# A change to a kernel

A Trainium2 kernel in Tile for eight cores. Each change is traced through the code before it is run; then its result is given, and at the end why.

## The inputs

From the reference program:

~~~python
D_MODEL = 1024
BATCH = 1
SEQ = 512
DEPTH = 1
SB_HEADS = 8
SB_HEAD_DIM = 64
SB_BLOCK = 128
DN_HEADS = 4
DN_KEY_DIM = 128
DN_VALUE_DIM = 128
DN_CONV = 4
DN_CHUNK = 64
D_FF = 2816
N_MOD = 9
EPS = 1e-6
SB_W = SB_HEADS * SB_HEAD_DIM
DN_QK_W = DN_HEADS * DN_KEY_DIM
DN_V_W = DN_HEADS * DN_VALUE_DIM
IN_SPLITS = (SB_W, SB_W, SB_W, DN_QK_W, DN_QK_W, DN_V_W, DN_V_W, DN_HEADS, DN_HEADS, D_MODEL, D_MODEL)
IN_WIDTH = 3 * SB_W + 2 * DN_QK_W + 2 * DN_V_W + 2 * DN_HEADS + 2 * D_MODEL
kernel_name = "hybrid_stickbreak_gdn_macaron_adaln"
_drawn_inputs = setup_float32
def setup_float32(seed: int = 0) -> dict:
    key = jax.random.key(0)
    ks = jax.random.split(key, 24)
    nrm = lambda k, shape, fan_in: jax.random.normal(k, shape, jnp.float32) * (fan_in ** -0.5)
    gain = lambda k, shape: 1.0 + 0.02 * jax.random.normal(k, shape, jnp.float32)
    dt = jnp.exp(jax.random.uniform(ks[14], (DEPTH, DN_HEADS), jnp.float32, np.log(1e-3), np.log(1e-1)))
    return {
        "x": jax.random.normal(ks[0], (BATCH, SEQ, D_MODEL), jnp.float32),
        "c": jax.random.normal(ks[1], (BATCH, D_MODEL), jnp.float32),
        "w_ada": nrm(ks[2], (DEPTH, D_MODEL, N_MOD * D_MODEL), D_MODEL),
        "b_ada": 0.02 * jax.random.normal(ks[3], (DEPTH, N_MOD * D_MODEL), jnp.float32),
        "g_ffn1": gain(ks[4], (DEPTH, D_MODEL)),
        "w_ffn1_in": nrm(ks[5], (DEPTH, D_MODEL, 2 * D_FF), D_MODEL),
        "w_ffn1_out": nrm(ks[6], (DEPTH, D_FF, D_MODEL), D_FF),
        "g_mix": gain(ks[7], (DEPTH, D_MODEL)),
        "w_in": nrm(ks[8], (DEPTH, D_MODEL, IN_WIDTH), D_MODEL),
        "g_q_sb": gain(ks[9], (DEPTH, SB_HEAD_DIM)),
        "g_k_sb": gain(ks[10], (DEPTH, SB_HEAD_DIM)),
        "w_conv": nrm(ks[11], (DEPTH, DN_CONV, 2 * DN_QK_W + DN_V_W), DN_CONV),
        "a_log": jnp.log(jax.random.uniform(ks[12], (DEPTH, DN_HEADS), jnp.float32, 1.0, 16.0)),
        "dt_bias": dt + jnp.log(-jnp.expm1(-dt)),
        "g_dn_out": gain(ks[13], (DEPTH, DN_VALUE_DIM)),
        "w_up_sb": nrm(ks[15], (DEPTH, SB_W, D_MODEL), SB_W),
        "w_up_dn": nrm(ks[16], (DEPTH, DN_V_W, D_MODEL), DN_V_W),
        "w_out": nrm(ks[17], (DEPTH, D_MODEL, D_MODEL), D_MODEL),
        "g_ffn2": gain(ks[18], (DEPTH, D_MODEL)),
        "w_ffn2_in": nrm(ks[19], (DEPTH, D_MODEL, 2 * D_FF), D_MODEL),
        "w_ffn2_out": nrm(ks[20], (DEPTH, D_FF, D_MODEL), D_FF),
    }
def setup_float32(seed=0):
    import zlib
    import numpy as np
    out = dict(_drawn_inputs(seed))
    spreads = {}
    factors = {'g_ffn1': 6.603,
     'g_mix': 5.443,
     'g_q_sb': 32.003,
     'g_k_sb': 32.314,
     'g_dn_out': 24.198,
     'g_ffn2': 21.437}
    for name, (base, spread) in spreads.items():
        noise = np.random.default_rng([zlib.crc32(name.encode()), seed]).standard_normal(out[name].shape)
        drawn = base * np.exp(spread * noise) if base else spread * noise
        out[name] = __import__('jax').numpy.asarray(drawn.astype(out[name].dtype))
    for name, factor in factors.items():
        out[name] = (out[name] * factor).astype(out[name].dtype)
    return out
def setup_inputs():
    return {k: jnp.asarray(v).astype(jnp.bfloat16) for k, v in setup_float32(0).items()}
~~~

## The kernel

This version passes the check below. Parts that the changes do not touch are left out, as marked.

~~~python
import numpy as np
import ml_dtypes
import concourse.bass as bass
import concourse.tile as tile
from concourse import mybir
bf = mybir.dt.bfloat16
f32 = mybir.dt.float32
AF = mybir.ActivationFunctionType
ALU = mybir.AluOpType
ACT_E = mybir.EngineType.Activation
SP_E = mybir.EngineType.SP
G8 = [list(range(8))]
EPS = 1e-6
FK = [(0, 128), (128, 128), (256, 96)]
def input_shard_spec():
    ax = ("core_a", "core_b", "hbm")
    return {
        "w_ffn1_out": (None, ax, None),
        "w_ada": (None, ax, None),
        "c": (None, ax),
    }
BANKS = dict(
    pma=[0], pmb=[4], tp=[1, 2, 3, 4], rp=[5], pB=[7], rp2=[4], hp=[4], pab=[0, 5, 6, 1], pa=[2], pb=[3],
    po=[0, 5, 6, 1, 2, 3, 0, 5], pr=[6, 1], pq=[4], pf=[2, 3, 6], wps=[5], wpt=[1],
    pba=[1], pk0=[0], pk1=[4], pk2=[5], pqk=[7], pvz=[6], pgb=[2], pgc=[1], pc=[3], pss=[1], pkk=[4],
    pD0=[1], pD1=[4], pP=[2, 0], ptk=[7], pkq=[5], ptv=[3], pqn=[3], pks=[7], prr=[5], pvt=[3],
    zp=[7, 6, 0], lp=[6, 7, 0], pY=[2, 1], pM=[4], pE=[2], pS=[1], pO=[3], pf_=[4], pys=[2],
    pus=[6, 0], pud=[4, 2], pw=[7, 3], po3=[7, 4, 0], pws=[4, 6])
def _consts():
    i = np.arange(128)
    ident = np.eye(128)
    incl = (i[:, None] <= i[None, :]) * 1.0
    ut = (i[:, None] > i[None, :]) * 1.0
    blk = ((i[:, None] // 64) == (i[None, :] // 64)) * 1.0
    sel = np.zeros((128, 128))
    sel[64 + np.arange(64), np.arange(64)] = 1.0
    nmask = np.where(i[:, None] < i[None, :], 0.0, -1e30)
    lv = []
    for b in (1, 2, 4, 8, 16, 32, 64):
        jb, ib = i[:, None] // b, i[None, :] // b
        lv.append(-1.0 * ((jb % 2 == 0) & (ib == jb + 1)))
    arr = np.concatenate([ident, incl, ut, blk, sel, nmask] + lv + [ident] * 4 + [-ident], axis=1)
    return arr.astype(ml_dtypes.bfloat16), incl.astype(np.float32)
def kernel(tc, ins, outs):
    nc = tc.nc
    V, S, P, T = nc.vector, nc.scalar, nc.gpsimd, nc.tensor
    out = outs[0]
    cb_np, cf_np = _consts()
    cb_d = nc.inline_tensor(cb_np, name="cst_b")
    cf_d = nc.inline_tensor(cf_np, name="cst_f")
    with tc.sbuf_pool(name="sb", bufs=1) as pool, tc.psum_pool(name="ps", bufs=1) as pp, \
            tc.manual_schedule(engines={ACT_E, SP_E, mybir.EngineType.PE, mybir.EngineType.DVE}):
        def st(shape, dt, name, tag=None):
            return pool.tile(shape, dt, name=name, tag=tag or name)
        uses = {}
        def ps(shape, dt, name):
            seq = BANKS[name]
            uses[name] = uses.get(name, -1) + 1
            return pp.tile(shape, dt, name=name, tag="b%d" % seq[uses[name] % len(seq)])
        def mm(o, l, r, a, z, skip=False):
            T.matmul(o, lhsT=l, rhs=r, start=a, stop=z, skip_group_check=skip)
        def keep_warm(rhs, n, name="wps"):
            wps = ps([128, 512], f32, name)
            for _ in range(n):
                mm(wps[:, 0:rhs.shape[1]], rhs[:, 0:128], rhs, True, True)
        def after(load, trig):
            tc.add_manual_dep(load.ins, trig.ins.name,
                              mybir.DependencyInfo(mybir.DependencyClass.Sync, mybir.DependencyReason.DATA),
                              reason="load yields the DMA queues to the exchange")
        D = nc.sync.dma_start
        S.preload_act_table_set("natural_log_exp_and_others")
        ccol = st([128, 1], bf, "ccol")
        D(out=ccol[:], in_=ins["c"].rearrange("o p -> p o"))
        wa = st([128, 9216], bf, "wa", "t_wa")
        D(out=wa[:, 0:2048], in_=ins["w_ada"][0][:, 0:2048])
        cb = st([128, cb_np.shape[1]], bf, "cb")
        ident = cb[:, 0:128]
        m_incl, m_ut, m_blk, m_sel, m_neg = (cb[:, 128 * k:128 * k + 128] for k in range(1, 6))
        lvm = [cb[:, 768 + 128 * k:896 + 128 * k] for k in range(7)]
        ident4 = cb[:, 768 + 896:768 + 896 + 512]
        nident = cb[:, 2176:2304]
        xt = st([128, 4, 1024], bf, "xt", "t_xt")
        xsrc = ins["x"][0].rearrange("(b p) d -> p b d", p=128)
        S.dma_start(out=cb[:, 0:128], in_=cb_d[:, 0:128])
        D(out=xt[:, 0], in_=xsrc[:, 0])
        S.dma_start(out=xt[:, 1], in_=xsrc[:, 1])
        D(out=xt[:, 2], in_=xsrc[:, 2])
        S.dma_start(out=xt[:, 3], in_=xsrc[:, 3])
        rows = st([96, 128], bf, "rows")
        rows2 = st([14, 128], bf, "rows2")
        for k, n in enumerate(("g_ffn1", "g_mix", "g_ffn2")):
            D(out=rows[8 * k:8 * k + 8], in_=ins[n][0].rearrange("(k p) -> k p", p=128))
        D(out=rows[24:96], in_=ins["b_ada"][0].rearrange("(k p) -> k p", p=128))
        pid = nc.sync.partition_id()
        h = pid // 2
        par = pid % 2
        oth = (1 - par) * 64
        w1 = st([128, 8, 2, 352], bf, "w1", "t_w")
        w1s = ins["w_ffn1_in"][0].rearrange("(k p) n -> p k n", p=128)
        w1o = st([128, 3, 1024], bf, "w1o", "t_wo")
        nhalf = st([128, 4], f32, "nhalf")
        phalf = st([128, 4], f32, "phalf")
        ones = st([128, 128], bf, "ones")
        onesf = st([128, 128], f32, "onesf")
        epst = st([128, 1], f32, "epst")
        one1 = st([128, 1], f32, "one1")
        epf = st([128, 1], f32, "epf")
        V.memset(ones[:], 1.0)
        V.memset(epst[:], EPS)
        V.memset(one1[:], 1.0)
        V.memset(onesf[:], 1.0)
        P.memset(phalf[:], 0.5)
        P.memset(epf[:], 16.0 * 128.0 * EPS * EPS)
        zeros = st([128, 512], bf, "zeros")
        P.memset(zeros[:], 0.0)
        cs = st([128, 4], f32, "cs")
        chl = st([128, 2], bf, "chl")
        S.activation(cs[:, 0:1], ccol[:], AF.Exp, scale=-1.0)
        V.tensor_scalar(cs[:, 1:2], cs[:, 0:1], 1.0, None, op0=ALU.add)
        V.reciprocal(cs[:, 2:3], cs[:, 1:2])
        V.tensor_tensor(cs[:, 3:4], cs[:, 2:3], ccol[:], op=ALU.mult)
        V.tensor_copy(chl[:, 0:1], cs[:, 3:4])
        V.tensor_tensor(chl[:, 1:2], cs[:, 3:4], chl[:, 0:1], op=ALU.subtract)
        def ada(b0, b1, name):
            nb = b1 - b0
            pm = ps([128, nb, 2], f32, "pm" + name)
            for b in range(nb):
                mm(pm[:, b], wa[:, 128 * (b0 + b):128 * (b0 + b) + 128], chl[:], True, True)
            mine = st([128, nb], f32, "mm" + name)
            V.tensor_reduce(mine[:], pm[:], axis=mybir.AxisListType.X, op=ALU.add)
            every = st([128, 8, nb], f32, "me" + name)
            with tc.collective(replica_groups=G8, shared_outs=[every[:]], sems=1) as cc:
                inc = cc.remote_dma_broadcast_einops(every[:], mine[:], remote_sem=cc.sems[0],
                                                     repeat="R p f -> S p R f")
                cc.wait_inc(cc.sems[0], inc, acquire=[every[:]])
                trig = cc.last_trigger
            return every, trig
        def ada_sum(every, nb, name):
            red = st([128, nb], f32, "mr" + name)
            V.tensor_reduce(red[:], every[:].rearrange("p r b -> p b r"), axis=mybir.AxisListType.X, op=ALU.add)
            return red
        ev0, trig_a = ada(0, 16, "a")
        for q in range(4):
            for ab in (0, 1):
                dl = D(out=w1[:, 2 * q:2 * q + 2, ab],
                       in_=w1s[:, 2 * q:2 * q + 2, bass.ds(pid * 352 + 2816 * ab, 352)])
                if q == 0 and ab == 0:
                    after(dl, trig_a)
        D(out=w1o[:, 0:2], in_=ins["w_ffn1_out"][0][0:256].rearrange("(k p) n -> p k n", p=128))
        D(out=w1o[0:96, 2], in_=ins["w_ffn1_out"][0][256:352])
        D(out=wa[:, 2048:9216], in_=ins["w_ada"][0][:, 2048:9216])
        D(out=cb[:, 128:], in_=cb_d[:, 128:])
# ... lines 153 to 172 left out
        wqk = st([128, 8, 128], bf, "wqk")
        wr = st([128, 8, 2, 128], bf, "wr")
        D(out=wba[:, :, 0:1], in_=wsrc[:, :, bass.ds(h + 3584, 1)])
        D(out=wba[:, :, 1:2], in_=wsrc[:, :, bass.ds(h + 3588, 1)])
# ... lines 177 to 183 left out
        def sqv(b, o, n, col):
            V.scalar_tensor_tensor(junk[:, 1, o:o + n], xt[:, b, o:o + n], 1.0, xt[:, b, o:o + n],
                                   op0=ALU.mult, op1=ALU.mult, accum_out=ss[:, col:col + 1])
        def gains(red, b0, jsh, jsc, gofs, name):
            g = st([128, 8], f32, "g" + name)
            t = st([128, 16], f32, "gt_" + name)
            V.tensor_tensor(t[:, 0:8], red[:, 8 * jsc - b0:8 * jsc - b0 + 8], vecs[:, 24 + 8 * jsc:32 + 8 * jsc], op=ALU.add)
            V.scalar_tensor_tensor(g[:], t[:, 0:8], 1.0, vecs[:, gofs:gofs + 8], op0=ALU.add, op1=ALU.mult)
            V.tensor_tensor(t[:, 8:16], red[:, 8 * jsh - b0:8 * jsh - b0 + 8], vecs[:, 24 + 8 * jsh:32 + 8 * jsh], op=ALU.add)
            return g, t[:, 8:16]
        S.activation(junk[:, 0], xt[:, 0], AF.Square, accum_out=ss[:, 0:1])
# ... lines 195 to 197 left out
        sqv(2, 512, 512, 4)
        V.tensor_tensor(ss[:, 2:3], ss[:, 2:3], ss[:, 4:5], op=ALU.add)
        rp = ps([128, 128], bf, "rp")
        tps = []
# ... lines 202 to 216 left out
        def scale_x(k):
            if k % 2:
                S.activation(u1[:, k], tps[k // 2][:, k % 2], AF.Copy, scale=g1[:, k:k + 1])
            else:
                V.tensor_scalar(u1[:, k], tps[k // 2][:, k % 2], g1[:, k:k + 1], None, op0=ALU.mult)
        def split(v, name):
            t = st([128, 8, 2], bf, name)
            V.tensor_copy(t[:, :, 0], v)
            V.tensor_tensor(t[:, :, 1], v, t[:, :, 0], op=ALU.subtract)
            return t
        def shift_mm(w, sh, name):
            o = st([128, 3, 2], f32, name)
            pws = ps([128, 3, 2, 2], f32, "pws")
            for m, (c, wd) in enumerate(FK):
                for ab in (0, 1):
                    for k in range(8):
                        mm(pws[0:wd, m, ab], w[:, k, ab, c:c + wd], sh[:, k], k == 0, k == 7, True)
            V.tensor_reduce(o[:, 0:2], pws[:, 0:2], axis=mybir.AxisListType.X, op=ALU.add)
            V.tensor_reduce(o[0:96, 2], pws[0:96, 2], axis=mybir.AxisListType.X, op=ALU.add)
            return o
        for k in range(4):
            scale_x(k)
        rxh = st([128, 2, 4], bf, "rxh")
        V.tensor_copy(rxh[:, 0], rx[:])
        V.tensor_tensor(rxh[:, 1], rx[:], rxh[:, 0], op=ALU.subtract)
        dgx = st([128, 2, 4, 128], bf, "dgx", "t_ggb")
        for i in (0, 1):
# ... lines 244 to 249 left out
        def rb1():
            pB = ps([128, 512], f32, "pB")
            for i in (0, 1):
                mm(pB[:], ones[:], dgx[:, i].rearrange("p b t -> p (b t)"), i == 0, i == 1)
            S.copy(rB[:, 0:256], pB[:, 0:256])
            V.tensor_copy(rB[:, 256:512], pB[:, 256:512])
            S.preload_act_table_set("silu_and_others")
        def ffn(uk, win, wout, name, mid=None, late=None, gate=None):
            hid = st([128, 3, 512], bf, "hid" + name, "t_hid")
            sil = st([128, 3, 512], f32, "sil" + name, "t_sil")
            def act(m, w, pa, pb):
                t = st([128, 2, 512], f32, "tg%d" % m, "t_part%d" % (m % 2))
                V.tensor_tensor(t[0:w, 0], pa[0:w], rB[0:w], op=ALU.mult)
                S.activation(sil[0:w, m], t[0:w, 0], AF.Silu, bias=ws1[0:w, m, 0:1])
                V.tensor_tensor(t[0:w, 1], pb[0:w], rB[0:w], op=ALU.mult)
                V.scalar_tensor_tensor(hid[0:w, m], t[0:w, 1], ws1[0:w, m, 1:2], sil[0:w, m],
                                       op0=ALU.add, op1=ALU.mult)
            acc = [ps([128, 512], f32, "pab") for _ in range(4)]
            for k in range(8):
# ... lines 269 to 314 left out
        def bcn(ap, n=4):
            return ap.unsqueeze(2).to_broadcast([128, n, 64])
        def rsum(i, recvs, gate, hprev, hn):
            pr = ps([128, 4, 64], f32, "pr")
            for r in range(8):
                mm(pr[:], ident, recvs[i][:, r], r == 0, r == 7)
            if gate is None:
                V.tensor_tensor(hn[:, 4 * i:4 * i + 4], pr[:], hprev[:, 4 * i:4 * i + 4], op=ALU.add)
                return
            t = st([128, 4, 64], f32, "rt" + hn.name, "t_rt%d" % i)
            V.tensor_tensor(t[:], pr[:], bcn(gate[:, 4 * i:4 * i + 4]), op=ALU.mult)
            V.tensor_tensor(hn[:, 4 * i:4 * i + 4], t[:], hprev[:, 4 * i:4 * i + 4], op=ALU.add)
        def norm_gather(hn, g, s, name, produce):
            sq = st([128, 8, 64], bf, "sq" + name, "t_sq")
# ... lines 329 to 343 left out
            for i in (0, 1):
                sl = slice(4 * i, 4 * i + 4)
                V.tensor_tensor(hg[:, sl], hg[:, sl], rb[:].unsqueeze(1).to_broadcast([128, 4, 64]), op=ALU.mult)
                V.tensor_tensor(un[i][:], hg[:, sl], bcn(s[:, sl]), op=ALU.add)
            keep_warm(un[1][:].rearrange("p n t -> p (n t)"), 8)
            trig = None
            with tc.collective(replica_groups=G8, shared_outs=[ug[0][:], ug[1][:]], sems=2) as cc:
                for i in (0, 1):
# ... lines 352 to 355 left out
                    trig = cc.last_trigger
            return (lambda k: ug[k // 4][:, :, k % 4]), ug, trig
        h0 = st([128, 8, 64], f32, "h0")
        md = {}
        def gate_half(j):
            g = st([128, 8], f32, "gt%d" % j)
            V.tensor_tensor(g[:], md["r1"][:, 8 * j - 16:8 * j - 8], vecs[:, 24 + 8 * j:32 + 8 * j], op=ALU.add)
            V.tensor_scalar(g[:], g[:], 0.5, None, op0=ALU.mult)
            return g
        def late1():
            md["r1"] = ada_sum(md["ev"], 56, "b")
            md["gt1"] = gate_half(2)
            md["2"] = gains(md["r1"], 16, 3, 4, 8, "2")
        def mid1():
            md["ev"] = ada(16, 72, "b")[0]
        rc1, trg1 = ffn(lambda k: u1[:, k], w1, w1o, "1", mid=mid1, late=late1)
        dl = D(out=wkq[:, :, 2, 0:64], in_=wsrc[:, :, bass.ds(h * 128 + oth + 2560, 64)])
        after(dl, trg1[0])
# ... lines 374 to 380 left out
        T.transpose(rp2[:, 0:14], rows2[0:14, :], ident[0:14, 0:14])
        S.copy(vecs[:, 96:110], rp2[:, 0:14])
        hp = ps([128, 8, 64], bf, "hp")
        for k in range(8):
            T.transpose(hp[:, k], xo[:, 128 * k:128 * k + 128], ident[0:64, 0:64])
        S.copy(h0[:], hp[:])
        dg = st([128, 12, 128], bf, "dg")
        for k in range(12):
# ... lines 389 to 397 left out
        def prod1(i):
            rsum(i, rc1, md["gt1"], h0, h1)
            if i == 0:
                keep_warm(rc1[0][:].rearrange("p r n t -> p (r n t)")[:, 0:512], 3)
# ... lines 402 to 413 left out
        s3h = split(md["3"][1], "s3h")
        dl = D(out=wr[:, :, 0], in_=wsrc[:, :, bass.ds(pid * 128 + 3592, 128)])
        after(dl, trg2)
        D(out=wr[:, :, 1], in_=wsrc[:, :, bass.ds(pid * 128 + 4616, 128)])
        wup = st([128, 8, 1024], bf, "wup", "t_wa")
        D(out=wup[0:64], in_=ins["w_up_sb"][0].rearrange("(r p) n -> p r n", p=64))
# ... lines 420 to 425 left out
        w2o = {}
        def w2_load(name, tag, m, a, b):
            t = st([128, b - a, 1024], bf, name, tag)
            o, w = FK[m]
            for r in range(a, b):
                w2o[m, r] = t[0:w, r - a]
            return D(out=t[0:w], in_=w2os[o:o + w, a:b])
        for ab in (0, 1):
            D(out=w2[:, :, ab], in_=w2s[:, :, bass.ds(pid * 352 + 2816 * ab, 352)])
        def p3(t):
            return t.rearrange("p (r t) -> p r t", r=8)
        def c4(t):
            return t.rearrange("p (c t) -> p c t", c=4)
        def bc(a):
            return a.unsqueeze(2).to_broadcast([128, 4, 128])
        def stream(p, w):
            for k in range(8):
                mm(p3(p[:]), w[:, k], u2(k), k == 0, k == 7)
                yield
        def draw(it, n):
            for _ in range(n):
                next(it, None)
# ... lines 448 to 454 left out
        def ba_half(half):
            for tb in range(4):
                for q in (0, 1):
                    for k in range(4 * half, 4 * half + 4):
                        mm(pba[64 * q:64 * q + 64, tb], ug2[half][:, 2 * tb + q, k % 4], wba[:, k], False, k == 7, True)
        mm(pba[:].rearrange("p a b -> p (a b)"), zeros[:, 0:128], zeros[:, 0:8], True, False, True)
        ba_half(0)
        draw(sk, 4)
        draw(sq_, 4)
        ba_half(1)
        draw(sk, 4)
        draw(sq_, 4)
        aa = st([128, 4], f32, "aa")
        ab_ = st([128, 4], f32, "ab_")
        beta = st([128, 4], f32, "beta")
        gg = st([128, 4], f32, "gg")
        ggb = st([128, 4, 128], f32, "ggb", "t_ggb")
        V.tensor_scalar(aa[:], pba[:, :, 1], nea[:, 1:2], None, op0=ALU.add)
        S.activation(ab_[:], aa[:], AF.Abs)
        S.activation(ab_[:], ab_[:], AF.Exp, scale=-1.0)
# ... lines 475 to 477 left out
        V.tensor_copy(pads[0][:, 3:515], pkqv[0][:])
        V.scalar_tensor_tensor(gg[:], aa[:], 0.0, ab_[:], op0=ALU.max, op1=ALU.add)
        V.tensor_scalar(gg[:], gg[:], nea[:, 0:1], None, op0=ALU.mult)
        V.tensor_copy(ggb[:], bc(gg[:]))
        V.tensor_scalar(beta[:], beta[:], 1.0, None, op0=ALU.add)
        V.reciprocal(beta[:], beta[:])
        gc = st([128, 4], f32, "gc")
# ... lines 485 to 487 left out
        E_ = c4(mx[:, 0:512])
        ETS = c4(mx[:, 512:1024])
        LT = c4(mx[:, 1024:1536])
        AT = c4(mx[:, 1536:2048])
        RH = mx[:, 2048:3072].rearrange("p (c a t) -> p c a t", c=4, a=2)
        Y = mx[:, 3072:4096].rearrange("p (c a t) -> p c a t", c=4, a=2)
        egB = st([128, 4, 128], bf, "egB")
        egl = st([128, 4], f32, "egl")
        def conv_mm(i):
            pc = ps([128, 512], f32, "pc")
            def go():
                for j in range(4):
                    mm(pc[:], dg[:, 4 * i + j], pads[i][:, j:j + 512], j == 0, j == 3)
                    yield
            return pc, go()
        def conv_post(i, pc):
            th_ = st([128, 512], f32, "thc%d" % i, "t_thc%d" % (i % 2))
            S.activation(th_[:], pc[:], AF.Tanh, scale=0.5)
            return lambda: V.scalar_tensor_tensor(kqv[:, i], th_[:], 1.0, pc[:], op0=ALU.add, op1=ALU.mult)
        pc0, cv0 = conv_mm(0)
        draw(cv0, 4)
        pgc = ps([128, 4], f32, "pgc")
        mm(pgc[:], cf[:], gg[:], True, True)
        pgb = ps([128, 4, 128], f32, "pgb")
        for c in range(4):
            mm(pgb[:, c], ggb[:, c], cf[:], True, True)
        draw(sv, 4)
        S.copy(pads[1][:, 3:515], pkqv[1][:])
        conv_post(0, pc0)()
        V.tensor_tensor(kqs[:, 0], kqv[:, 0], kqv[:, 0], op=ALU.mult)
        V.tensor_copy(gc[:], pgc[:])
        for c in range(4):
            V.tensor_scalar(da[:, c], pgb[:, c], gc[:, c:c + 1], 0.0, op0=ALU.subtract, op1=ALU.min)
        S.activation(E_, da[:], AF.Exp)
        S.activation(egc[:], gc[:], AF.Exp)
# ... lines 523 to 529 left out
        for c in range(4):
            mm(pss[:, c:c + 1], kqs[:, 0, 128 * c:128 * c + 128], ones[:, 0:1], True, True)
        draw(svz, 5)
        sse = st([128, 4], f32, "sse")
        V.tensor_scalar(sse[:], pss[:], 4.0 * EPS, None, op0=ALU.add)
        Sj = st([128, 4], f32, "Sj")
        V.reciprocal(Sj[:], sse[:])
        V.tensor_tensor(Sj[:], Sj[:], beta[:], op=ALU.mult)
        V.tensor_tensor(ETS, E_, m_incl.unsqueeze(1).to_broadcast([128, 4, 128]), op=ALU.mult)
# ... lines 539 to 551 left out
        pc1, cv1 = conv_mm(1)
        draw(cv1, 4)
        sttq = conv_post(1, pc1)
        ptk = ps([128, 4, 128], bf, "ptk")
        for c in range(4):
            T.transpose(ptk[:, c], kqv[:, 0, 128 * c:128 * c + 128], ident)
        Kd = st([128, 4, 128], bf, "Kd")
        def rhk(c):
            S.activation(RH[:, c, 1], ptk[:, c], AF.Copy, scale=egc[:, c:c + 1])
            S.activation(Kd[:, c], ptk[:, c], AF.Copy, scale=kdf[:, c:c + 1])
        rhk(0)
        draw(sv, 2)
        pD = []
        Dsb = []
# ... lines 566 to 570 left out
            for c in (0, 1):
                mm(pD[g][:, 0, c], Nl[:, 0, 2 * g + c], ident, False, False, True)
                mm(pD[g][:, 1, c], ident, Nl[:, 0, 2 * g + c], False, False, True)
            dsb = st([128, 2, 2, 128], bf, "Dsb%d" % g)
            Dsb.append(dsb)
        V.tensor_copy(Dsb[0][:], pD[0][:])
        S.copy(Dsb[1][:], pD[1][:])
        draw(sv, 2)
        S.copy(pads[2][:, 3:515], pkqv[2][:])
        def halves(ap, l, e):
            return ap.rearrange("p (j e b) -> p j e b", e=2, b=1 << l)[:, :, e]
        def halves2(ap, l, e):
            return ap.rearrange("p c (j e b) -> p c j e b", e=2, b=1 << l)[:, :, :, e]
        pPg = [ps([128, 2, 64], f32, "pP") for _ in (0, 1)]
        def lv_p(g, l):
            for c in (0, 1):
                mm(pPg[g][:, c].rearrange("p (j b) -> p j b", b=1 << l), Nl[:, l, 2 * g + c],
                   halves(Dsb[g][:, 0, c], l, 0), True, True, True)
        def lv_z(g, l):
            V.tensor_copy(halves2(Pz[:, l - 1, 2 * g:2 * g + 2], l, 0),
                          pPg[g][:].rearrange("p c (j b) -> p c j b", b=1 << l))
        def lv_u(g, l):
            pz = Pz[:, l - 1, 2 * g:2 * g + 2]
            for c in (0, 1):
                if l < 6:
                    mm(halves(pD[g][:, 0, c], l, 0), Dsb[g][:, 1, c], halves(pz[:, c], l, 0), False, False, True)
                mm(halves(pD[g][:, 1, c], l, 1), pz[:, c], halves(Dsb[g][:, 1, c], l, 1), False, l == 6, True)
        def lv_c(g, l):
            for a in ((0, 1) if l < 6 else (1,)):
                V.tensor_copy(halves2(Dsb[g][:, a], l, a), halves2(pD[g][:, a], l, a))
        def level(l, fills=()):
            f = list(fills) + [None] * 4
            def fill(i):
                if f[i] is not None:
                    f[i]()
            lv_z(0, l)
            fill(0)
            lv_u(0, l)
            if l > 1:
                lv_c(1, l - 1)
            fill(1)
            lv_p(1, l)
            lv_c(0, l)
            fill(2)
            if l < 6:
                lv_p(0, l + 1)
            lv_z(1, l)
            fill(3)
            lv_u(1, l)
            if l == 6:
                lv_c(1, 6)
        def D_(*its):
            def go():
                for it, n in its:
                    draw(it, n)
            return go
        lv_p(0, 1)
        level(1, [D_((svz, 1)), D_((svz, 2)), sttq])
        for c in range(1, 4):
            rhk(c)
        pqk = ps([128, 512], f32, "pqk")
        sqk = stream(pqk, wqk)
        gz = st([128, 512], f32, "gz")
        S.preload_act_table_set("silu_and_others")
        S.activation(gz[64:128], pvz[64:128], AF.Silu)
        pc2, cv2 = conv_mm(2)
        level(2, [D_((cv2, 1)), D_((cv2, 2)), D_((cv2, 1), (sqk, 1)), D_((sqk, 2))])
        S.activation(kqv[:, 2], pc2[:], AF.Silu)
        S.preload_act_table_set("natural_log_exp_and_others")
        QgT = st([128, 512], bf, "QgT")
        P.tensor_tensor(QgT[:], kqv[:, 1], egB[:].rearrange("p c t -> p (c t)"), op=ALU.mult)
        w2_load("w2o2", "wkq", 1, 0, 3)
        level(3, [D_((sqk, 2)), D_((sqk, 2)), D_((sqk, 1))])
        qks = st([128, 512], bf, "qks")
        S.activation(qks[:], pqk[:], AF.Square)
        vT = st([64, 512], bf, "vT")
        S.copy(vT[:], pvz[0:64])
        pkq = ps([128, 4, 128], f32, "pkq")
        def kq_mm():
            for c in range(4):
                mm(pkq[:, c], kqv[:, 0, 128 * c:128 * c + 128], kqv[:, 1, 128 * c:128 * c + 128], True, True)
        def at():
            for c in range(4):
                S.activation(AT[:, c], pkq[:, c], AF.Copy, scale=Sj[:, c:c + 1])
            P.tensor_tensor(AT, AT, ETS, op=ALU.mult)
        pqn = ps([128, 512], f32, "pqn")
        rqk = st([128, 512], f32, "rqk", "t_ggb")
        def qn_mm():
            mm(pqn[:], m_blk, qks[:], True, True)
            S.activation(rqk[:], pqn[:], AF.Ln, scale=1.0 / 64, bias=epst[:])
            S.activation(rqk[:], rqk[:], AF.Exp, scale=-0.5)
        tv = {}
        def tv_mm():
            ptv = tv["p"] = ps([128, 4, 128], bf, "ptv")
            for c in range(4):
                T.transpose(ptv[:, c], kqv[:, 2, 128 * c:128 * c + 128], ident)
        level(4, [kq_mm, qn_mm, at, tv_mm])
        for c in range(4):
            S.activation(RH[:, c, 0], tv["p"][:, c], AF.Copy, scale=nk[:, c:c + 1])
        prr = ps([128, 512], f32, "prr")
        sr0 = stream(prr, wr[:, :, 0])
        qkn = st([128, 512], bf, "qkn")
        pks = ps([64, 512], f32, "pks")
        kn = st([64, 512], bf, "kn")
        def ks_mm():
            mm(pks[:], m_sel[:, 0:64], qkn[:], True, True)
            S.copy(kn[:], pks[:])
        banks = [[(3, 0), (1, 128)], [(2, 0)], [(0, 0)]]
        sbt = {}
        sbn = {}
        sbl = {}
        def sb_scores(bi):
            w = sum(512 - 128 * b for b, _ in banks[bi])
            zp = ps([128, w], f32, "zp")
            for b, o in banks[bi]:
                wb = 512 - 128 * b
                mm(zp[:, o:o + wb], kn[:, 128 * b:128 * b + 128], qkn[0:64, 128 * b:512], True, False, True)
                mm(zp[:, o:o + 128], ident, m_neg, False, True, True)
            ls = st([128, w], f32, "ls%d" % bi, "t_ls%d" % bi)
            rp_ = st([128, w], f32, "rp%d" % bi, "t_rp%d" % bi)
            sp_ = st([128, w], bf, "sp%d" % bi)
            nl_ = st([128, w], bf, "nl%d" % bi)
            S.activation(ls[:], zp[:], AF.Abs)
            S.activation(ls[:], ls[:], AF.Exp, scale=-1.0)
            S.activation(ls[:], ls[:], AF.Ln, bias=one1[:])
            S.activation(rp_[:], zp[:], AF.Relu)
            if bi < 2:
                P.tensor_tensor(sp_[:], rp_[:], ls[:], op=ALU.add)
            wt_ = st([128, w], bf, "wT%d" % bi)
            for b, o in banks[bi]:
                sbt[b] = (sp_, nl_, wt_, o)
            sbn[bi] = (sp_, nl_, zp, ls, rp_, wt_)
        def sb_nl(bi):
            sp_, nl_, zp, ls, rp_, _ = sbn[bi]
            if bi == 2:
                V.tensor_tensor(sp_[:], rp_[:], ls[:], op=ALU.add)
            V.scalar_tensor_tensor(nl_[:], zp[:], 0.0, ls[:], op0=ALU.min, op1=ALU.subtract)
        def sb_weights_mm(bi):
            w = sum(512 - 128 * b for b, _ in banks[bi])
            lp = ps([128, w], f32, "lp")
            for b, o in banks[bi]:
                wb = 512 - 128 * b
                sp_, nl_, wt_, _ = sbt[b]
                mm(lp[:, o:o + wb], nident, nl_[:, o:o + wb], True, False, True)
                mm(lp[:, o:o + wb], m_ut, sp_[:, o:o + wb], False, b == 3, True)
                for b2 in range(b + 1, 4):
                    s2_, _, _, o2 = sbt[b2]
                    mm(lp[:, o + 128 * (b2 - b):o + wb], ones[:], s2_[:, o2:o2 + 512 - 128 * b2], False, b2 == 3, True)
            sbl[bi] = lp
        def sb_weights_exp(bi):
            S.activation(sbn[bi][5][:], sbl[bi][:], AF.Exp, scale=-1.0)
        level(5, [D_((sr0, 1)),
                  lambda: (draw(sr0, 1), V.scalar_tensor_tensor(qkn[:], pqk[:], gqk[:, 0:1], rqk[:], op0=ALU.mult, op1=ALU.mult)),
                  lambda: (draw(sr0, 1), ks_mm()), D_((sr0, 1))])
        S.activation(kqs[:, 1], kqv[:, 1], AF.Square, scale=float(np.sqrt(4.0 * 16384.0 * EPS)))
        sb_scores(0)
        level(6, [D_((sr0, 1)), D_((sr0, 1)), None, D_((sr0, 1))])
        w2_load("w2o0", "t_u1", 0, 0, 4)
        sb_scores(1)
        draw(sr0, 1)
        rs = st([128, 8, 2, 64], bf, "rs", "t_recv1")
        pYs = []
        for g in (0, 1):
            pY = ps([128, 2, 2, 128], f32, "pY")
            for c in (0, 1):
                mm(pY[:, c].rearrange("p a d -> p (a d)"), Dsb[g][:, 1, c],
                   RH[:, 2 * g + c].rearrange("p a d -> p (a d)"), True, True)
            pYs.append(pY)
        draw(sr0, 8)
        S.copy(rs[:, :, 0], p3(prr[:]))
        sb_scores(2)
        prr = ps([128, 512], f32, "prr")
        sr1 = stream(prr, wr[:, :, 1])
        pM = ps([128, 2, 128], f32, "pM")
        MT = st([128, 2, 128], bf, "MT")
        Sts = [None]
        def y_copy(g, a):
            V.tensor_copy(Y[:, 2 * g:2 * g + 2, a], pYs[g][:, :, a])
        def mt(c):
            mm(pM[:, c - 1], Y[:, c, 1], Kd[:, c], True, True)
            V.scalar_tensor_tensor(MT[:, c - 1], ident, egl[:, c:c + 1], pM[:, c - 1], op0=ALU.mult, op1=ALU.subtract)
        def state(c):
            pS = ps([128, 128], f32, "pS")
            mm(pS[:], Kd[:, c], Y[:, c, 0], True, c == 0)
            if c:
                mm(pS[:], MT[:, c - 1], Sts[c][:], False, True)
            stt = st([128, 128], bf, "St%d" % (c + 1))
            V.tensor_copy(stt[:], pS[:])
            Sts.append(stt)
        y_copy(0, 1)
        y_copy(0, 0)
        y_copy(1, 1)
        y_copy(1, 0)
        mt(1)
        state(0)
        mt(2)
        pE = ps([128, 3, 128], f32, "pE")
        for c in range(3):
            mm(pE[:, c], Y[:, c + 1, 1], AT[:, c + 1], True, True)
        pvt = ps([128, 4, 64], bf, "pvt")
        for c in range(4):
            T.transpose(pvt[:, c], vT[:, 128 * c:128 * c + 128], ident[0:64, 0:64])
        draw(sr1, 2)
        state(1)
        draw(sr1, 2)
        QeT = st([128, 3, 128], bf, "QeT")
        V.tensor_tensor(QeT[:], QgT[:, 128:512].rearrange("p (c t) -> p c t", c=3), pE[:], op=ALU.subtract)
        vsb = st([128, 4, 64], bf, "vsb")
        V.tensor_copy(vsb[:], pvt[:])
        sb_nl(0)
        state(2)
        sb_nl(1)
        draw(sr1, 2)
        draw(sr1, 8)
        w2_load("w2o3", "wr", 1, 3, 5)
        S.copy(rs[:, :, 1], p3(prr[:]))
        pO = ps([128, 4, 128], f32, "pO")
        for c in range(4):
            mm(pO[:, c], Y[:, c, 0], AT[:, c], True, c == 0)
            if c:
                mm(pO[:, c], Sts[c][:], QeT[:, c - 1], False, True)
        pOf = pO[:].rearrange("p c t -> p (c t)")
        sb_weights_mm(1)
        sb_nl(2)
        sqo = st([128, 512], bf, "sqo")
        S.activation(sqo[:], pOf, AF.Square)
        V.scalar_tensor_tensor(gz[64:128], gz[64:128], gdn[64:128], pOf[64:128], op0=ALU.mult, op1=ALU.mult)
        sb_weights_exp(1)
        pf_ = ps([128, 512], f32, "pf_")
        mm(pf_[:], ones[:], kqs[:, 1], True, False)
        mm(pf_[:], ones[:], sqo[:], False, True)
        ff = st([128, 512], f32, "ff", "t_ff")
        S.activation(ff[64:128], pf_[64:128], AF.Ln, scale=1.0 / 128, bias=epf[64:128])
        S.activation(ff[64:128], ff[64:128], AF.Exp, scale=-0.5)
        sb_weights_mm(0)
        sb_weights_exp(0)
        sb_weights_mm(2)
        sb_weights_exp(2)
        yT = st([128, 512], bf, "yT")
        pys = ps([64, 512], f32, "pys")
        mm(pys[:], zeros[:, 0:64], zeros[:], True, False, True)
        for b in (2, 3, 1, 0):
            wb = 512 - 128 * b
            _, _, wt_, o = sbt[b]
            mm(pys[:, 128 * b:512], vsb[:, b], wt_[:, o:o + wb], False, b == 0, True)
        V.tensor_tensor(yT[64:128], gz[64:128], ff[64:128], op=ALU.mult)
        V.tensor_copy(yT[0:64, 0:256], pys[:, 0:256])
        S.copy(yT[0:64, 256:512], pys[:, 256:512])
        S.preload_act_table_set("silu_and_others")
        keep_warm(QgT[:], 3, "wpt")
        rrv = st([128, 8, 2, 64], bf, "rrv", "t_recv0")
        yr = st([128, 8, 64], bf, "yr")
        with tc.collective(replica_groups=G8, shared_outs=[rrv[:], yr[:]], sems=2) as cc:
            inc = cc.remote_dma_broadcast_einops(
                rrv[:].rearrange("p r n t -> p r (n t)"), rs[:].rearrange("p r n t -> p r (n t)"),
                remote_sem=cc.sems[0], rearrange="R p S f -> S p R f")
            cc.wait_inc(cc.sems[0], inc, acquire=[rrv[:]])
            inc = cc.remote_dma_broadcast_einops(
                yr[:], yT[:].rearrange("p (s t) -> p s t", s=8),
                remote_sem=cc.sems[1], rearrange="R p S f -> S p R f")
            cc.wait_inc(cc.sems[1], inc, acquire=[yr[:]])
            trig_y = cc.last_trigger
        after(w2_load("w2o1", "t_xt", 0, 4, 8), trig_y)
        pw = [ps([128, 4, 64], f32, "pw") for _ in (0, 1)]
        for p in pw:
            mm(p[:].rearrange("p n t -> p (n t)"), zeros[:, 0:128], zeros[:, 0:256], True, False, True)
        keep_warm(yT[:], 3, "wpt")
        th = st([128, 8, 2, 64], f32, "th", "t_sil")
        S.activation(th[:], rrv[:], AF.Tanh, scale=0.5)
        S.preload_act_table_set("natural_log_exp_and_others")
        m1 = st([128, 8, 64], f32, "m1", "t_part0")
        m2 = st([128, 8, 64], f32, "m2", "t_part1")
        mg = st([128, 8, 64], bf, "mg")
        for i in (0, 1):
            sl = slice(4 * i, 4 * i + 4)
            pus = ps([128, 4, 64], f32, "pus")
            pud = ps([128, 4, 64], f32, "pud")
            for n in range(4 * i, 4 * i + 4):
                for r in range(8):
                    mm(pus[:, n - 4 * i], wup[0:64, r, 128 * n:128 * n + 128], yr[0:64, r], r == 0, r == 7, True)
                    mm(pud[:, n - 4 * i], wup[64:128, r, 128 * n:128 * n + 128], yr[64:128, r], r == 0, r == 7, True)
            V.scalar_tensor_tensor(m1[:, sl], th[:, sl, 0], 1.0, pus[:], op0=ALU.add, op1=ALU.mult)
            V.scalar_tensor_tensor(m2[:, sl], th[:, sl, 1], 1.0, pud[:], op0=ALU.add, op1=ALU.mult)
            V.tensor_tensor(mg[:, sl], m1[:, sl], m2[:, sl], op=ALU.add)
        for i in (0, 1):
            for n in range(8):
                for k in range(4 * i, 4 * i + 4):
                    mm(pw[n // 4][:, n % 4], wo[:, k, 128 * n:128 * n + 128], mg[:, k], False, k == 7, True)
        h2 = st([128, 8, 64], f32, "h2")
        h2t = st([128, 8, 64], f32, "h2t", "da")
        g3 = md["3"][0]
        hb = [st([128, 4, 64], bf, "hb%d" % i, "t_un%d" % i) for i in (0, 1)]
        ug = [st([128, 8, 4, 64], bf, "ugu%d" % i, "t_ug%d" % i) for i in (0, 1)]
        sq3 = st([128, 8, 64], bf, "sq3", "t_sq")
        rbg = st([128, 8, 64], f32, "rbg", "t_hg")
        rb3 = st([128, 64], f32, "rb3", "t_rb")
        pq = ps([128, 64], f32, "pq")
        for i in (0, 1):
            sl = slice(4 * i, 4 * i + 4)
            V.tensor_tensor(h2t[:, sl], pw[i][:], bcn(gt2[:, sl]), op=ALU.mult)
            V.tensor_tensor(h2[:, sl], h2t[:, sl], h1[:, sl], op=ALU.add)
            V.tensor_tensor(hb[i][:], h2[:, sl], bcn(g3[:, sl]), op=ALU.mult)
            S.activation(sq3[:, sl], h2[:, sl], AF.Square)
        wsb = shift_mm(w2, s3h, "wsb")
        keep_warm(mg[:].rearrange("p n t -> p (n t)"), 3)
        for k in range(8):
            mm(pq[:], ones[:], sq3[:, k], k == 0, k == 7)
        S.activation(rb3[:], pq[:], AF.Ln, scale=1.0 / 1024, bias=epst[:])
        S.activation(rb3[:], rb3[:], AF.Exp, scale=-0.5)
        S.preload_act_table_set("silu_and_others")
        keep_warm(sq3[:].rearrange("p n t -> p (n t)"), 3)
        with tc.collective(replica_groups=G8, shared_outs=[ug[0][:], ug[1][:], rbg[:]], sems=3) as cc:
            for i in (0, 1):
                inc = cc.remote_dma_broadcast_einops(
                    ug[i][:].rearrange("p r n t -> p r (n t)"), hb[i][:].rearrange("p n t -> p (n t)"),
                    remote_sem=cc.sems[i], repeat="R p f -> S p R f")
                cc.wait_inc(cc.sems[i], inc, acquire=[ug[i][:]])
            inc = cc.remote_dma_broadcast_einops(rbg[:], rb3[:], remote_sem=cc.sems[2], repeat="R p f -> S p R f")
            cc.wait_inc(cc.sems[2], inc, acquire=[rbg[:]])
            trig_u = cc.last_trigger
        def u3(k):
            return ug[k // 4][:, :, k % 4]
        after(w2_load("w2o4", "t_wa", 1, 5, 8), trig_u)
        w2_load("w2o5", "t_wout", 2, 0, 8)
        hid = st([128, 3, 512], bf, "hid3", "t_hid")
        hr = st([128, 3, 8, 64], bf, "hr3", "t_wo")
        sil = st([128, 3, 512], f32, "sil3", "t_sil")
        def act2(m, w, pa, pb):
            t = st([128, 2, 512], f32, "tf%d" % m, "t_part%d" % (m % 2))
            rb_ = rbg[0:w].rearrange("p r t -> p (r t)")
            V.tensor_tensor(t[0:w, 0], pa[0:w], rb_, op=ALU.mult)
            S.activation(sil[0:w, m], t[0:w, 0], AF.Silu, bias=wsb[0:w, m, 0:1])
            V.tensor_tensor(t[0:w, 1], pb[0:w], rb_, op=ALU.mult)
            V.scalar_tensor_tensor(hid[0:w, m], t[0:w, 1], wsb[0:w, m, 1:2], sil[0:w, m], op0=ALU.add, op1=ALU.mult)
        def fin(acc, m, w, ks):
            for k in ks:
                for ab in (0, 1):
                    mm(acc[ab][0:w], w2[:, k, ab, 128 * m:128 * m + w], u3(k), k == 0, k == 7)
        acc = [[ps([128, 512], f32, "pab") for _ in (0, 1)] for _ in (0, 1)]
        for m in (0, 1):
            fin(acc[m], m, 128, range(4))
        for m in (0, 1):
            fin(acc[m], m, 128, range(4, 8))
            act2(m, 128, *acc[m])
        acc.append([ps([128, 512], f32, "pa"), ps([128, 512], f32, "pb")])
        fin(acc[2], 2, 96, range(8))
        act2(2, 96, *acc[2])
# ... lines 918 to 934 left out
        def out_mm(i, a, b, ms):
            p = po3[i]
            for m in ms:
                w = FK[m][1]
                for r in range(8):
                    for n in range(a, b):
                        mm(p[:, n - a], w2o[m, r][:, 128 * n:128 * n + 128], hr[0:w, m, r],
                           False, m == 2 and r == 7, True)
        def finish(i, a, b):
            V.tensor_tensor(h3t[:, a:b], po3[i][:], gt3[:, a:b].unsqueeze(2).to_broadcast([128, b - a, 64]), op=ALU.mult)
            V.tensor_tensor(h3[:, a:b], h3t[:, a:b], h2[:, a:b], op=ALU.add)
        def turn(i, a, b):
            pf = ps([64, b - a, 128], bf, "pf")
            for n in range(a, b):
                T.transpose(pf[:, n - a], h3[:, n], ident)
            S.copy(fos[i][:], pf[:].rearrange("p n d -> p (n d)"))
        out_mm(0, *pieces[0], (0, 1))
        out_mm(1, *pieces[1], (0, 1))
# ... lines 953 to 971 left out
~~~

## The check

Each version is built for the chip and then run in the instruction-level simulator with its race detector on. The run must end, and the outputs must be finite and agree with the reference within bounds. A version can fail by a data race, a semaphore race, a deadlock, NaN or inf, wrong values, a read of memory that it has not written, or a refusal by the build. The simulator fills memory that was never written with NaN and refuses most reads of bytes that still belong to an earlier tile. Tile gives a tile its slot at its first write; tiles of one tag take their slots in the order in which the code first writes them, while other ready work may be reordered; a deadlock over slots is found when the kernel is built.

## Change 1, to the kernel above

~~~diff
--- before.py
+++ after.py
@@ -23,8 +23,8 @@
     pma=[0], pmb=[4], tp=[1, 2, 3, 4], rp=[5], pB=[7], rp2=[4], hp=[4], pab=[0, 5, 6, 1], pa=[2], pb=[3],
     po=[0, 5, 6, 1, 2, 3, 0, 5], pr=[6, 1], pq=[4], pf=[2, 3, 6], wps=[5], wpt=[1],
     pba=[1], pk0=[0], pk1=[4], pk2=[5], pqk=[7], pvz=[6], pgb=[2], pgc=[1], pc=[3], pss=[1], pkk=[4],
-    pD0=[1], pD1=[4], pP=[2, 0], ptk=[7], pkq=[5], ptv=[3], pqn=[3], pks=[7], prr=[5], pvt=[3],
-    zp=[7, 6, 0], lp=[6, 7, 0], pY=[2, 1], pM=[4], pE=[2], pS=[1], pO=[3], pf_=[4], pys=[2],
+    pD0=[1], pD1=[4], pP=[2, 0], ptk=[7], pkq=[5], ptv=[3], pqn=[3], pks=[7], prr=[6], pvt=[3],
+    zp=[7, 5, 0], lp=[5, 7, 0], pY=[2, 1], pM=[4], pE=[2], pS=[1], pO=[3], pf_=[4], pys=[2],
     pus=[6, 0], pud=[4, 2], pw=[7, 3], po3=[7, 4, 0], pws=[4, 6])
 def _consts():
     i = np.arange(128)
@@ -693,8 +693,8 @@
             S.activation(ls[:], zp[:], AF.Abs)
             S.activation(ls[:], ls[:], AF.Exp, scale=-1.0)
             S.activation(ls[:], ls[:], AF.Ln, bias=one1[:])
-            S.activation(rp_[:], zp[:], AF.Relu)
             if bi < 2:
+                S.activation(rp_[:], zp[:], AF.Relu)
                 P.tensor_tensor(sp_[:], rp_[:], ls[:], op=ALU.add)
             wt_ = st([128, w], bf, "wT%d" % bi)
             for b, o in banks[bi]:
@@ -703,7 +703,7 @@
         def sb_nl(bi):
             sp_, nl_, zp, ls, rp_, _ = sbn[bi]
             if bi == 2:
-                V.tensor_tensor(sp_[:], rp_[:], ls[:], op=ALU.add)
+                V.scalar_tensor_tensor(sp_[:], zp[:], 0.0, ls[:], op0=ALU.max, op1=ALU.add)
             V.scalar_tensor_tensor(nl_[:], zp[:], 0.0, ls[:], op0=ALU.min, op1=ALU.subtract)
         def sb_weights_mm(bi):
             w = sum(512 - 128 * b for b, _ in banks[bi])
@@ -723,11 +723,9 @@
                   lambda: (draw(sr0, 1), V.scalar_tensor_tensor(qkn[:], pqk[:], gqk[:, 0:1], rqk[:], op0=ALU.mult, op1=ALU.mult)),
                   lambda: (draw(sr0, 1), ks_mm()), D_((sr0, 1))])
         S.activation(kqs[:, 1], kqv[:, 1], AF.Square, scale=float(np.sqrt(4.0 * 16384.0 * EPS)))
-        sb_scores(0)
-        level(6, [D_((sr0, 1)), D_((sr0, 1)), None, D_((sr0, 1))])
+        level(6, [D_((sr0, 1)), lambda: sb_scores(0), D_((sr0, 1)), D_((sr0, 1))])
         w2_load("w2o0", "t_u1", 0, 0, 4)
         sb_scores(1)
-        draw(sr0, 1)
         rs = st([128, 8, 2, 64], bf, "rs", "t_recv1")
         pYs = []
         for g in (0, 1):
@@ -759,36 +757,36 @@
             Sts.append(stt)
         y_copy(0, 1)
         y_copy(0, 0)
-        y_copy(1, 1)
-        y_copy(1, 0)
         mt(1)
         state(0)
+        y_copy(1, 1)
+        state(1)
+        y_copy(1, 0)
         mt(2)
         pE = ps([128, 3, 128], f32, "pE")
         for c in range(3):
             mm(pE[:, c], Y[:, c + 1, 1], AT[:, c + 1], True, True)
+        QeT = st([128, 3, 128], bf, "QeT")
+        V.tensor_tensor(QeT[:], QgT[:, 128:512].rearrange("p (c t) -> p c t", c=3), pE[:], op=ALU.subtract)
+        draw(sr1, 2)
+        state(2)
         pvt = ps([128, 4, 64], bf, "pvt")
         for c in range(4):
             T.transpose(pvt[:, c], vT[:, 128 * c:128 * c + 128], ident[0:64, 0:64])
-        draw(sr1, 2)
-        state(1)
-        draw(sr1, 2)
-        QeT = st([128, 3, 128], bf, "QeT")
-        V.tensor_tensor(QeT[:], QgT[:, 128:512].rearrange("p (c t) -> p c t", c=3), pE[:], op=ALU.subtract)
         vsb = st([128, 4, 64], bf, "vsb")
         V.tensor_copy(vsb[:], pvt[:])
         sb_nl(0)
-        state(2)
         sb_nl(1)
         draw(sr1, 2)
-        draw(sr1, 8)
-        w2_load("w2o3", "wr", 1, 3, 5)
-        S.copy(rs[:, :, 1], p3(prr[:]))
         pO = ps([128, 4, 128], f32, "pO")
         for c in range(4):
             mm(pO[:, c], Y[:, c, 0], AT[:, c], True, c == 0)
             if c:
                 mm(pO[:, c], Sts[c][:], QeT[:, c - 1], False, True)
+        draw(sr1, 8)
+        S.copy(rs[:, :, 1], p3(prr[:]))
+        w2_load("w2o3", "wr", 1, 3, 5)
+        sb_weights_mm(1)
         pOf = pO[:].rearrange("p c t -> p (c t)")
         sb_weights_mm(1)
         sb_nl(2)
~~~

### Trace

1. The hunks in order.
 - BANKS: prr goes from bank 5 to 6, zp from [7,6,0] to [7,5,0], lp from [6,7,0] to [5,7,0]. pY=[2,1] and pS=[1] stay.
 - `sb_scores`: the Relu into `rp_` runs only for bi 0 and 1.
 - `sb_nl(2)`: sp2 comes from `zp` by max/add instead of from `rp_`.
 - `sb_scores(0)` moves into slot 1 of level 6; one `draw(sr0, 1)` after `sb_scores(1)` goes away.
 - The order of y_copy, mt, state, pE, QeT and pvt changes; this touches PSUM tags b1, b2, b3, b4 and tiles Y, MT, St1 to St3.
 - `draw(sr1, ...)`, the copy into rs and the "w2o3" load move behind pO.
 - A line `sb_weights_mm(1)` is added; the old one remains as context two lines later, so lp is taken four times.

2. Bank 6 for prr. The earlier printed tenant in this phase is pvz. Its printed readers are `S.activation(gz[64:128], pvz[64:128], AF.Silu)` and `S.copy(vT[:], pvz[0:64])`, both issued before level 4. The first prr write is the first sr0 draw, in level 5. The second prr follows `S.copy(rs[:, :, 0], p3(prr[:]))`. No later work has to finish before either tile can start.

3. Bank 5 for zp(1). pkq was there; its readers are the four `S.activation(AT[:, c], pkq[:, c], ...)` in level 4. `sb_scores(1)` comes after level 6. The tag is free by then.

4. Are the sr0 matmuls still all issued? Level 5 draws 4. Level 6 draws at slots 0, 2 and 3, making 7. The remaining `draw(sr0, 8)` issues the eighth, and further `next` calls return None. The copy of prr follows it, with k == 7 done. For sr1 the new draws are 2 + 2 + 8, again all eight before `S.copy(rs[:, :, 1], ...)`, and before "w2o3" overwrites the tag wr.

5. `sb_scores(0)` inside level 6. It reads kn and qkn, both written in level 5 (`ks_mm`, and the lambda before it). zp(0) takes bank 7 after pks, whose reader is `S.copy(kn[:], pks[:])`, issued earlier. The open accumulations pD0 and pD1 sit in banks 1 and 4, so the start flag in bank 7 clears none of their bits; the Trainium skill's PSUM page confines that clear to the output's own bank.

6. sp2 without Relu. `V.scalar_tensor_tensor(sp_[:], zp[:], 0.0, ls[:], op0=ALU.max, op1=ALU.add)` takes one PSUM input and one SBUF input, which VectorE may do. ls2 is written by three ScalarE activations in `sb_scores(2)`. The value max(z,0) + ls matches the former one. The tile rp2 is now neither written nor read, so it never takes a slot. This change holds.

7. The doubled `sb_weights_mm(1)`. Call 0 goes to bank 5, after zp(1), whose last reader is `sb_nl(1)`, issued before. Call 1 goes to bank 7, after zp(0), last read by `sb_nl(0)`, also before. `sb_weights_mm(0)` is call 2, bank 0, after zp(2), last read in `sb_nl(2)`, issued before it. `sb_weights_mm(2)` is call 3, index 3 % 3 = 0, bank 5, after the first lp(1), which has writes only, earlier on TensorE. `sbl[1]` names the second tile, complete, and `sb_weights_exp(1)` reads that. Each call begins with a start matmul over the block. So this is duplicated work giving the same numbers.

8. The reordered recurrence. Which banks? `pYs` is built in the loop over g: g = 0 takes index 0, bank 2; g = 1 takes index 1, bank 1. `state(c)` does `pS = ps([128, 128], f32, "pS")`, always bank 1. Thus pYs[1] and the first pS share tag b1, a pool with bufs=1. pS of `state(0)` can have the slot only after all accesses to pYs[1] are done.

9. The readers of pYs[1]: `V.tensor_copy(Y[:, 2 * g:2 * g + 2, a], pYs[g][:, :, a])` for g = 1, that is `y_copy(1, 1)` and `y_copy(1, 0)`, both on VectorE. In the old order all four y_copy calls preceded `mt(1)` and `state(0)`, so both reads were ahead. In the new order the VectorE sequence is: y_copy(0,1), y_copy(0,0), the MT[0] operation of mt(1), `V.tensor_copy(stt[:], pS[:])` of state(0), y_copy(1,1), the copy of state(1), y_copy(1,0).

10. Can those reads get ahead of the copy of state(0)? The kernel runs under `tc.manual_schedule(engines={ACT_E, SP_E, ..PE, ..DVE})`, which names both PE and DVE, so the written order is taken as their queue order; ScalarE/VectorE queues are strict FIFO, as the Trainium skill's PSUM page states. The chain by hand:
 - TensorE: `mm(pS[:], Kd[:, 0], Y[:, 0, 0], True, True)` is the first write of pS, needing slot b1, hence y_copy(1,1) and y_copy(1,0).
 - VectorE: the St1 copy needs that matmul's result.
 - VectorE: y_copy(1,1) stands behind the St1 copy, and y_copy(1,0) behind that and the St2 copy.
 The cycle is state(0) matmul → y_copy(1,0) → St1 copy → state(0) matmul.

11. Could another slot relieve it? pS has a single-entry bank list and the tag has one buffer; the pY list was not altered. The matmul cannot start beside the live pYs[1], and no other line releases that tile. The second half of the cycle exists too: state(1)'s copy is ahead of y_copy(1,0), which is the second reader.

12. The rest of the reordering. mt(2) reads Y[:,2,1], written by y_copy(1,1) before it. state(1) reads Y[:,1,0] and MT[0], both from earlier lines. pE takes bank 2 after pYs[0], whose two readers come first. state(2) reads MT[1] and Y[:,2,0] after y_copy(1,0). pvt and then pO share bank 3, with vsb's copy between them. Data dependences all point backwards; only the slot of b1 points forwards.

13. Weighing. The doubled score matmuls are harmless and the bank swaps hold. The b1 cycle does not depend on timing: it follows from the written order of two manually scheduled engines and one slot, and it would be found over slots at build time, before any simulated instruction. The one uncertainty is whether VectorE work may be moved past a blocked copy despite the manual schedule. The forecast is a deadlock at the first `state(0)`.

Verdict before the run: it deadlocks (chance of passing: 6 in 100).

### Result

The version deadlocked.

~~~text
concourse.bass_interp.DeadlockException: Deadlock detected!
Tile pS_1149 (needed by I-1150, InstMatmult from kernel.py::61) is waiting for a slot of tag 'b1' of pool 'ps' (bufs=1); all of that tag's slots are held by pY_1126.
Tile w2o3_1199 (needed by I-1200, InstDMACopy from kernel.py::432) is waiting for a slot of tag 'wr' of pool 'sb' (bufs=1); all of that tag's slots are held by wr_203.
If the tiles on a line above must be live at the same time, raise bufs= for their tag or give some of them another tag.
Core 0, ins I-1152, InstTensorCopy from kernel.py::756 deadlocked waiting for instruction I-1150, InstMatmult from kernel.py::61 to complete in instruction I-1152
Core 0, ins I-1153, InstTensorCopy from kernel.py::746 deadlocked waiting for instruction I-1152, InstTensorCopy from kernel.py::756 to start in instruction I-1153
Core 0, ins I-1155, InstMatmult from kernel.py::61 deadlocked waiting for instruction I-1150, InstMatmult from kernel.py::61 to start in instruction I-1155
Core 0, ins I-1156, InstMatmult from kernel.py::61 deadlocked waiting for instruction I-1152, InstTensorCopy from kernel.py::756 to complete in instruction I-1156
Core 0, ins I-1156, InstMatmult from kernel.py::61 deadlocked waiting for instruction I-1155, InstMatmult from kernel.py::61 to start in instruction I-1156
Core 0, ins I-1158, InstTensorCopy from kernel.py::756 deadlocked waiting for instruction I-1156, InstMatmult from kernel.py::61 to complete in instruction I-1158
Core 0, ins I-1158, InstTensorCopy from kernel.py::756 deadlocked waiting for instruction I-1153, InstTensorCopy from kernel.py::746 to start in instruction I-1158
Core 0, ins I-1159, InstTensorCopy from kernel.py::746 deadlocked waiting for instruction I-1153, InstTen
~~~

## Trying a fix

Steps 8 to 11 found it: `pS_1149`, needed by I-1150 of `state(0)`, waits for b1, held by `pY_1126`; I-1152 is the St1 copy, I-1153 `y_copy(1, 1)`. The `w2o3_1199` line is a consequence. The printed message is cut. Bank 3 lets pS start and keeps the new order.

~~~diff
--- before.py
+++ after.py
@@ -25,5 +25,5 @@
     pba=[1], pk0=[0], pk1=[4], pk2=[5], pqk=[7], pvz=[6], pgb=[2], pgc=[1], pc=[3], pss=[1], pkk=[4],
     pD0=[1], pD1=[4], pP=[2, 0], ptk=[7], pkq=[5], ptv=[3], pqn=[3], pks=[7], prr=[6], pvt=[3],
-    zp=[7, 5, 0], lp=[5, 7, 0], pY=[2, 1], pM=[4], pE=[2], pS=[1], pO=[3], pf_=[4], pys=[2],
+    zp=[7, 5, 0], lp=[5, 7, 0], pY=[2, 1], pM=[4], pE=[2], pS=[3], pO=[3], pf_=[4], pys=[2],
     pus=[6, 0], pud=[4, 2], pw=[7, 3], po3=[7, 4, 0], pws=[4, 6])
 def _consts():
~~~

Bank 3 is past pqn and ptv, whose ScalarE readers are queued before `state(0)`. All three pS tiles come before pvt and pO, and each is read by its state copy on VectorE. So b1 no longer closes a cycle. The new risk is a second fault hidden by the early stop, from the doubled `sb_weights_mm(1)` or the unwritten rp2; by count of banks and readers both look harmless. Chance of passing: 88 in 100.

The patched version passed the check.

The run confirms that `pS=[3]` cures the fault; the patched version was not run on a chip. It keeps the new order, and undoes no line of the change. What it gives up is any overlap of pvt with the last pS, since both now use bank 3. The doubled `sb_weights_mm(1)` and the unwritten rp2 passed as well. The second call is redundant and could go.

## Why change 1 failed

The deciding rule, from the message and the code, is that a tile of a one-slot tag waits until every access to the earlier holder, read or write, is done. The change put both `y_copy` calls for g = 1 behind the St1 copy on VectorE, and that copy needs the first write of pS. In the kernel before the change all four `y_copy` calls preceded `mt(1)` and `state(0)`, so both readers of `pYs[1]` were ahead of the first write of pS on b1.

On a chip. The build stops while the instructions are being ordered, so no program exists and nothing reaches a chip.

The trace in hindsight. The forecast was right. Steps 8 to 11 decided it: the two bank lists, the two late readers, and the fixed VectorE order. Step 10 rested partly on reading `tc.manual_schedule` as a fixed order for the engines it names, and step 13 kept that as its one uncertainty; the "to start in" lines settle it. Steps 2 to 6 on the moved tiles and draws fit the patched version, which keeps those edits. Step 7's view that two `sb_weights_mm(1)` calls do no harm also fits: the patched version keeps both and passed. Step 1 is wrong in one detail that does not bear on the fault: of the sr1 draws only `draw(sr1, 8)` moves behind pO. One `draw(sr1, 2)` is dropped, and the two that remain still come before pO, as step 4's count has them.

To carry over. When a change reorders work on engines whose order is fixed, list for each tag, in SBUF or PSUM, whose slots are all taken, every access to the tile that must give up its slot and the first write of the tile that takes it. Check that no such access sits behind work that needs that write, directly or through another engine.
